# A change to a kernel

A Trainium2 kernel in raw Bass. Each change is traced through the code before it is run; then its result is given, and at the end why.

## The inputs

From the reference program:

~~~python
D_MODEL = 1024
BATCH = 1
SEQ = 1024
DEPTH = 1
DEC_BATCH = 8
DEC_SEQ = 1
PAST_LEN = 2048
PAGE_SIZE = 128
NSA_HEADS = 8
NSA_KV_HEADS = 2
NSA_GROUP = NSA_HEADS // NSA_KV_HEADS
HEAD_DIM = 64
ROPE_DIM = HEAD_DIM // 4
ROPE_THETA = 500000.0
CMP_BLOCK = 32
CMP_STRIDE = 16
SEL_BLOCK = 64
SEL_TOPN = 16
WINDOW = 512
Q_BLOCK = 128
FORCE_BONUS = 1000.0
N_NSA_ROWS = 4
DN_HEADS = 4
DN_HEAD_DIM = 128
DN_WIDTH = DN_HEADS * DN_HEAD_DIM
DN_CONV = 4
DN_CHUNK = 64
N_GROUPS = 4
EXPERTS_PER_GROUP = 8
N_EXPERTS = N_GROUPS * EXPERTS_PER_GROUP
TOP_K = 2
D_EXPERT = 512
MOE_BLOCK = 128
EPS = 1e-6
NSA_Q_COLS = NSA_HEADS * HEAD_DIM
NSA_KV_COLS = NSA_KV_HEADS * HEAD_DIM
SPLIT_SIZES = (NSA_Q_COLS,) + (NSA_KV_COLS,) * 6 + (NSA_HEADS * 3, 3 * DN_WIDTH, DN_HEADS, DN_HEADS, DN_WIDTH, D_MODEL, D_MODEL)
IN_COLS = sum(SPLIT_SIZES)
kernel_name = 'hybrid_nsa_gdn_hmoe_step'
~~~

The reference program's inputs, by name, type and shape:

~~~text
x_prompt: float32 [1, 1024, 1024]
x_sample: float32 [8, 1, 1024]
cache_nsa: float32 [1, 160, 128, 4, 2, 64]
page_table: int32 [8, 16]
state_win: float32 [1, 8, 512, 2, 2, 64]
state_dn_conv: float32 [1, 8, 3, 1536]
state_dn_S: float32 [1, 8, 4, 128, 128]
norm_mix: float32 [1, 1024]
w_in: float32 [1, 1024, 5408]
q_norm: float32 [1, 64]
k_norm: float32 [1, 3, 64]
cmp_pos: float32 [1, 2, 32, 64]
w_cmp: float32 [1, 2, 32, 64, 64]
dn_conv_w: float32 [1, 4, 1536]
dn_A_log: float32 [1, 4]
dn_dt_bias: float32 [1, 4]
dn_norm: float32 [1, 128]
w_proj_a: float32 [1, 512, 1024]
w_proj_b: float32 [1, 512, 1024]
w_out: float32 [1, 1024, 1024]
norm_ffn: float32 [1, 1024]
w_router_g: float32 [1, 1024, 4]
b_router_g: float32 [1, 4]
w_router_e: float32 [1, 1024, 32]
b_router_e: float32 [1, 32]
w_gate: float32 [1, 32, 1024, 512]
w_up: float32 [1, 32, 1024, 512]
w_down: float32 [1, 32, 512, 1024]
~~~

## The kernel

This version passes the check below. Parts that the changes do not touch are left out, as marked.

~~~python
from contextlib import ExitStack
import numpy as np
import concourse.bass as bass
from concourse import mybir
BF16 = mybir.dt.bfloat16
F32 = mybir.dt.float32
I32 = mybir.dt.int32
ALU = mybir.AluOpType
ACT = mybir.ActivationFunctionType
AX = mybir.AxisListType
P = 128
D = 1024
KD = D // P
# ... lines 14 to 16 left out
NT = TP // P
# ... lines 18 to 21 left out
NH, NKV, HD = 8, 2, 64
ROT = 8
DH, DD = 4, 128
DW = DH * DD
NE, NG, EPG = 32, 4, 8
# ... lines 27 to 35 left out
FIXED = 3
# ... lines 37 to 58 left out
RAB, RZ, RW = 1304, 1312, 1824
def constants():
    cols, where, at = [], {}, 0
# ... lines 62 to 115 left out
    def at(self, name, offset, shape, dt=F32):
        self.n += 1
        return self.nc.alloc_sbuf_tensor_at(f"{name}_{self.n}", shape, dt, offset=offset)
# ... lines 119 to 132 left out
        self.L, self.start, self.end = L, start, end
# ... lines 134 to 143 left out
A_R = A_OB + DH * TT * 4
A_RS = A_R + NT * RW * 4
A_DN = A_RS + RW * 4
A_OA = A_DN + 12 * TT * 4
# ... lines 148 to 153 left out
A_PIECE = A_R + 128
# ... lines 155 to 157 left out
def keep_awake(nc, C, bank, n):
    for i in range(n):
        nc.tensor.matmul(bank[:, 0:256], C["ident"], C["wide"], start=True, stop=True)
# ... lines 161 to 167 left out
def block_project(nc, L, PS, C, constants_in, table, x_p, x_s, norm_gain, w_in, hT, R, Rs, dnT, state_conv, conv_w, A_log, dt_bias, q_norm, k_norm, state_win, ab_p, ab_s,
# ... lines 169 to 172 left out
    with ctx:
        sem = L.signals.named("p_")
# ... lines 175 to 184 left out
        N = Region(L, A_DN, A_OA)
# ... lines 186 to 190 left out
        F = Region(L, A_FREE, A_END - 512)
# ... lines 192 to 196 left out
        gain = F("q_gain", [P, 3, HD])
# ... lines 198 to 207 left out
        for c, (pieces, at) in enumerate(loads):
# ... lines 209 to 242 left out
        def _(sp):
# ... lines 244 to 269 left out
            sp.dma_start(gain[:, 2, :], k_norm[1].unsqueeze(0).to_broadcast([P, HD])).then_inc(gain_loaded, 16)
# ... lines 271 to 284 left out
        def _(pe):
# ... lines 286 to 288 left out
                    ins = nc.tensor.transpose(PS[4][:, c * NR:(c + 1) * NR], rows[0:NR, c * P:(c + 1) * P], C["ident"][0:NR, 0:NR])
# ... lines 290 to 296 left out
                    ins = nc.tensor.transpose(PS[7][0:3 + TS, x * P:(x + 1) * P], dnT[:, 4 * j + x, TP - 3:TT], C["ident"])
# ... lines 298 to 302 left out
                    ins = nc.tensor.matmul(PS[4][0:n, 8 * t + c:8 * t + c + 1], acc[:, c % 2, t * P:t * P + n], C["ones"][:, 0:1], start=True, stop=True)
# ... lines 304 to 315 left out
                        ins = nc.tensor.transpose(out[:, t * P:(t + 1) * P], rn[:, k:k + 1].to_broadcast([P, P]), C["ident"])
                else:
                    ins = nc.tensor.transpose(out[:, 0:TS], rn[0:TS, 64 + c:65 + c].to_broadcast([TS, P]), C["ident"][0:TS, 0:TS])
                ins.then_inc(bcast_done, 1)
            def turn(t):
                pe.wait_ge(xn_ready, t + 1)
                if t >= 2:
                    pe.wait_ge(ht_done, t - 1)
                n = sizes[t]
                for k in range(KD):
                    ins = nc.tensor.transpose(PS[4 + 2 * (t % 2) + k // 4][:, (k % 4) * P:(k % 4) * P + n],
                                              xn[0:n, t % 2, k * P:(k + 1) * P], C["ident"][0:n, 0:n])
                ins.then_inc(turned, 1)
# ... lines 329 to 423 left out
        def _(pool):
            pool.wait_ge(head_loaded, 16)
            for t, n in enumerate(sizes):
                pool.wait_ge(squares_done, t + 1)
                pool.tensor_scalar(rms[0:n, t:t + 1], rms[0:n, t:t + 1], 1.0 / D, EPS, ALU.mult, ALU.add).then_inc(msq_done, 1)
# ... lines 429 to 456 left out
        def _(dve):
# ... lines 458 to 555 left out
            nc.vector.tensor_scalar(gain[:, 0, :], gain[:, 0, :], HD ** -0.5, None, ALU.mult).then_inc(gain_ready, 1)
# ... lines 557 to 574 left out
def block_delta(nc, L, PS, C, dnT, ab, S_out, s_stored):
    ctx = ExitStack()
    with ctx:
        sem = L.signals.named("g_")
        gsum_done, gcol_ready, rows_tp, grow_done, kk_done, qk_done = map(sem, ("gsum", "gcol", "rows_tp", "grow", "kk", "qk"))
# ... lines 580 to 592 left out
        B, A, low = ([t(f"{n}{i}", C4) for i in range(2)] for n in ("B", "A", "A_low"))
# ... lines 594 to 626 left out
                    ins = nc.tensor.transpose(PS[7][:, hs[h]], gcol[c % 2][:, h:h + 1].to_broadcast([P, P]), C["ident"])
# ... lines 628 to 635 left out
                    nc.tensor.transpose(PS[0][:, hs[h]], dnT[:, 4 + h, tok(c)], C["ident"])
                for h in heads:
                    ins = nc.tensor.transpose(PS[1][:, hs[h]], dnT[:, 8 + h, tok(c)], C["ident"])
# ... lines 639 to 747 left out
        def _(pool):
            def mask(c, l):
                if NL * c + l >= 2:
                    pool.wait_ge(w_done[1], NL * c + l - 1)
                nc.gpsimd.tensor_tensor(B[l % 2][:, :, :], bc64(C[f"level{LV[l]}"]), A[c % 2][:, :, :], ALU.mult).then_inc(mask_done, 1)
            def start(c):
# ... lines 754 to 756 left out
                nc.gpsimd.tensor_tensor(Bf[:, :, :], bc64(C["level1"]), A[c % 2][:, :, :], ALU.mult).then_inc(first_mask, 1)
# ... lines 758 to 782 left out
        def _(dve):
# ... lines 784 to 799 left out
            def coefficients(c):
# ... lines 801 to 806 left out
                nc.vector.tensor_tensor(A[i][dn, :, :], D1[dn, :, 64:P], beta(dn), ALU.mult).then_inc(a_ready, 1)
# ... lines 808 to 923 left out
def block_gate_compress(nc, L, PS, C, state_S, ab_s, S_out, s_stored, dnT, R, Rs, dn_norm, obT, gates_p, gates_s, qT, kT, cmp_pos, w_cmp, cpos, kv_cmp):
    ctx = ExitStack()
    with ctx:
        sem = L.signals.named("h_")
        gain_loaded, silu_done, zg_done, sq_done, ss_done, mean_done, r_done, y_done, y_tp_done, ob_act, ob_dve, dve_step = map(
            sem, ("gain", "silu", "zg", "sq", "ss", "mean", "r", "y", "y_tp", "ob_act", "ob_dve", "dve_step"))
        qk_tp_done, q_copied, k_copied = map(sem, ("qk_tp", "q_copied", "k_copied"))
# ... lines 931 to 937 left out
        T = Region(L, A_FREE, A_OS + 2048)
        sq, gain = T("h_sq", [P, 2, DH, P]), T("h_gain", [P, P])
# ... lines 940 to 947 left out
        tiles = [(dnT[:, 8:12, c * P:(c + 1) * P], R[:, c, RZ:RW].rearrange("p (h n) -> p h n", h=DH)) for c in range(NT)]
# ... lines 949 to 954 left out
        def _(sp):
# ... lines 956 to 963 left out
            sp.dma_start(gain[:, :], dn_norm.unsqueeze(0).to_broadcast([P, P])).then_inc(gain_loaded, 16)
# ... lines 965 to 1001 left out
        def _(pool):
# ... lines 1003 to 1009 left out
            for c, (o, z) in enumerate(tiles):
                pool.wait_ge(silu_done, c + 1)
                nc.gpsimd.tensor_tensor(z, z, gain[:, :].unsqueeze(1).to_broadcast([P, DH, P]), ALU.mult).then_inc(zg_done, 1)
            pool.wait_ge(silu_done, NT + 1)
            nc.gpsimd.tensor_tensor(zs[:, :], zs[:, :], gain[:, :], ALU.mult).then_inc(zg_done, 1)
# ... lines 1015 to 1017 left out
        def _(dve):
# ... lines 1019 to 1030 left out
            nc.vector.tensor_tensor(twin[:, :], C["ident"][:, 0:64], C["ident"][:, 64:P], ALU.add).then_inc(twin_ready, 1)
# ... lines 1032 to 1086 left out
        def _(pe):
            for x in range(2 * DH):
                ins = nc.tensor.transpose(PS[6][:, x * TS:(x + 1) * TS], ab_s[0:TS, 0, x:x + 1].to_broadcast([TS, P]), C["ident"][0:TS, 0:TS])
            ins.then_inc(row_done, 1)
            for c, n, x in cases:
# ... lines 1092 to 1094 left out
                    ins = nc.tensor.transpose(PS[2 * (c % 2)][:, j * P:j * P + n], x[:, j * P:(j + 1) * P], C["ident"][0:n, 0:n])
# ... lines 1096 to 1099 left out
                    ins = nc.tensor.transpose(PS[2 * (c % 2) + 1][:, j * P:j * P + n], x[:, at:at + P], C["ident"][0:n, 0:n])
                ins.then_inc(qk_tp_done, 1)
                if c == 1:
                    pe.wait_ge(pos_loaded, 16)
                    nc.tensor.transpose(PS[7][0:64, 0:64], pos[:, :], C["ident"][0:64, 0:64]).then_inc(pos_tp, 1)
# ... lines 1105 to 1111 left out
                    ins = nc.tensor.matmul(out, bv[:, h, b:b + 1].to_broadcast([P, P]), C["ident"], start=False, stop=True)
# ... lines 1113 to 1141 left out
            def turn(c):
                pe.wait_ge(y_done, c + 1)
                if c >= 4:
                    pe.wait_ge((ob_act, ob_dve)[c % 2], (c - 4) // 2 + 1)
                for h in range(DH):
                    ins = nc.tensor.transpose(turned[c % 4][:, h * P:(h + 1) * P], tiles[c][1][:, h, :], C["ident"])
                ins.then_inc(y_tp_done, 1)
# ... lines 1149 to 1162 left out
            nc.tensor.transpose(PS[3][:, 0:P], zs[:, :], C["ident"]).then_inc(y_tp_done, 1)
# ... lines 1164 to 1169 left out
def block_cmp_norm(nc, L, PS, C, k_gain, n, B, kc, kcT, base, end, bank=0, values=None):
    ctx = ExitStack()
    with ctx:
        sem = L.signals.named(f"r{B}_")
        loaded, mean_done, r_done, k_ready, tp_done, copied, dve_step = map(sem, ("loaded", "mean", "r", "k_ready", "tp", "copied", "dve_step"))
        T = Region(L, base, end)
        gain = T("r_gain", [P, HD])
# ... lines 1177 to 1182 left out
        def _(sp):
            sp.dma_start(gain[:, :], k_gain.unsqueeze(0).to_broadcast([P, HD])).then_inc(loaded, 16)
# ... lines 1185 to 1195 left out
        def _(dve):
# ... lines 1197 to 1213 left out
            for s in range(B):
                dve.wait_ge(tp_done, s + 1)
                nc.vector.tensor_copy(kcT[:, s, 0:n], PS[bank + s % 2][:, 0:n]).then_inc(copied, 1)
        @block.tensor
        def _(pe):
            pe.wait_ge(k_ready, 1)
            for s in range(B):
                if s >= 2:
                    pe.wait_ge(copied, s - 1)
                nc.tensor.transpose(PS[bank + s % 2][:, 0:n], kc[:, s, :], C["ident"][0:n, 0:n]).then_inc(tp_done, 1)
def block_attend_prompt(nc, L, PS, C, qT, kT, kcT, kv_cmp, R, gates, oaT):
# ... lines 1225 to 1227 left out
    with ctx:
        sem = L.signals.named("a_")
        masks_ready, spread_ready, s_done, max_done, exp_done, sc_ready, tp_done, act_pt, dve_pt, pv_done, fin_done, o_done, dve_step, pool_step = map(
            sem, ("masks", "spread", "s", "max", "exp", "sc", "tp", "act_pt", "dve_pt", "pv", "fin", "o", "dve_step", "pool_step"))
        T = Region(L, A_MID - 2 * TT * 4, A_OA)
# ... lines 1233 to 1261 left out
        def at(i, branch, k):
            return (CMP, SEL + k * P, WINB + (k - window(i)) * P)[branch]
# ... lines 1264 to 1287 left out
        def _(pe):
            def score(u, k):
# ... lines 1290 to 1292 left out
                for piece in seg[k]:
# ... lines 1294 to 1296 left out
                    for part in piece:
                        branch, a, k0, tiles, col = part
# ... lines 1299 to 1317 left out
            def turn(f):
                u, k, n, quad = stream[f]
                i, j = units[u]
                if f >= 2:
                    pe.wait_ge(act_pt if on_act[f - 2] else dve_pt, copied[f - 2])
                bank = PS[4 + f % 2]
                if quad is None:
                    pe.wait_ge(spread_ready, u + 1)
                    for b in range(3):
                        ins = nc.tensor.transpose(bank[:, b * P:(b + 1) * P], spread[:, b * P:(b + 1) * P], C["ident"])
                else:
                    pe.wait_ge(exp_done, piece_base[u] + len(pieces(i)[0]) if k == 0 else piece_base[u + 1])
                    for x, (branch, g, at, keys, kt) in enumerate(quad):
                        ins = nc.tensor.transpose(bank[0:keys, x * P:(x + 1) * P], Pb[u % 2][:, g, at:at + keys], C["ident"])
                ins.then_inc(tp_done, 1)
# ... lines 1333 to 1361 left out
        def copy_quad(engine, f):
            u, k, n, quad = stream[f]
            engine.wait_ge(tp_done, f + 1)
# ... lines 1365 to 1380 left out
        def _(dve):
            step = Steps(dve, dve_step)
            def maxima(u, k):
# ... lines 1384 to 1387 left out
                for piece in seg[k]:
                    dve.wait_ge(s_done, n + 1)
                    for part in piece:
                        branch, a, k0, tiles, col = part
# ... lines 1392 to 1436 left out
        def _(pool):
            def widen(u):
                pool.wait_ge(sc_ready, u + 1)
                if u:
                    pool.wait_ge(tp_done, last_of_unit[u - 1] + 1)
# ... lines 1442 to 1454 left out
        def _(act):
            def exps(u, k):
# ... lines 1457 to 1459 left out
                if u >= 2:
                    act.wait_ge(tp_done, last_of_unit[u - 2] + 1)
                    act.wait_ge(sc_ready, u - 1)
                seen = 0
                for piece in seg[k]:
# ... lines 1465 to 1468 left out
                    for part in piece:
                        branch, a, k0, tiles, col = part
# ... lines 1471 to 1491 left out
class Values:
    def __init__(self, nc, L, cache, pages):
        self.cache, self.pages = cache, pages
        self.loaded = [nc.alloc_semaphore(f"value_loaded{i}") for i in range(2)]
# ... lines 1496 to 1507 left out
def block_window_keys(nc, L, PS, C, state_win, page_table, qT, kT, gates_s, qbd, snew, g64, pages, sw, cache, stage, key_loaded):
    ctx = ExitStack()
    with ctx:
        sem = L.signals.named("w_")
        zeroed, qbd_ready, loaded, pages_loaded, other_loaded, tp_done, act_copied, dve_copied, own_done, s_done, new_done = map(
# ... lines 1513 to 1536 left out
        def _(pe):
# ... lines 1538 to 1542 left out
            for b in range(TS):
# ... lines 1544 to 1546 left out
                    ins = nc.tensor.transpose(PS[b % 4][:, t * P:(t + 1) * P], kw[:, b, t, :], C["ident"])
                ins.then_inc(tp_done, 1)
# ... lines 1549 to 1553 left out
        def _(act):
            for b in range(0, TS, 2):
                act.wait_ge(tp_done, b + 1)
                nc.scalar.copy(kwT[:, b, :], PS[b % 4]).then_inc(act_copied, 1)
        @block.vector
        def _(dve):
            for b in range(1, TS, 2):
                dve.wait_ge(tp_done, b + 1)
# ... lines 1562 to 1567 left out
def block_cache_keys(nc, L, PS, C, cache, pages, w_cmp, cpos, qbd, kcs, vcs, stage, key_loaded, values):
    ctx = ExitStack()
    with ctx:
        sem = L.signals.named("k_")
        twin_ready, w_loaded, tp_done, act_copied, dve_copied, half_done, x_act, x_dve, s_done, kv_done, c_copied = map(
# ... lines 1573 to 1577 left out
        Y = Region(L, A_DN + 36864, A_OA - 2080)
# ... lines 1579 to 1583 left out
        def copies(engine, parity, done):
            def copy(b, n):
                half, q = n // 6, n % 6
                engine.wait_ge(tp_done, QS * b + n + 1)
# ... lines 1588 to 1626 left out
        def _(sp):
            for s in range(2, len(steps)):
                if s >= 3:
                    sp.wait_ge(tp_done, 6 * (s - 2))
                load_keys(sp, cache, pages, stage, key_loaded, s)
            sp.wait_ge(tp_done, 6 * 14)
# ... lines 1633 to 1636 left out
        def _(pool):
            values.load(pool, values.pool_loaded, 0, 16)
            values.load(pool, values.pool_loaded, 64, 66)
            pool.wait_ge(tp_done, 6 * 14)
# ... lines 1641 to 1644 left out
        def _(pe):
            def turn(b, n):
                half, q = n // 6, n % 6
                s = 2 * b + half
                if q == 0:
                    pe.wait_ge(key_loaded[s % 3], 16 * HP * (s // 3 + 1))
                m = QS * b + n
                if m >= 2:
                    pe.wait_ge((act_copied, dve_copied)[m % 2], (m - 2) // 2 + 1)
                for k in range(4):
                    ins = nc.tensor.transpose(PS[4 + n % 2][:, k * P:(k + 1) * P], stage[s % 3][:, 4 * (q % 2) + k, q // 2, :], C["ident"])
                ins.then_inc(tp_done, 1)
# ... lines 1657 to 1697 left out
        def _(dve):
            nc.vector.tensor_tensor(twin[:, :], C["ident"][:, 0:64], C["ident"][:, 64:P], ALU.add).then_inc(twin_ready, 1)
# ... lines 1700 to 1704 left out
        at = (MA0, MB0)[n // 4] + 512 * h + P * (n % 4)
# ... lines 1706 to 1708 left out
        at = 512 * h + P * (n % 4)
# ... lines 1710 to 1716 left out
def block_attend_sample(nc, L, PS, C, values, state_win, kcsT, vcs, qbd, snew, g64, sw, Rs, oaT, w_in, wg, g_loaded, w_a, w_b, wp, p_loaded):
    ctx = ExitStack()
    with ctx:
        sem = L.signals.named("b_")
# ... lines 1721 to 1753 left out
        def _(pe):
# ... lines 1755 to 1760 left out
            nc.tensor.transpose(PS[7][0:NCS, 0:64], pcg[:, 0:NCS], C["ident"][0:64, 0:64]).then_inc(ct_done, 1)
# ... lines 1762 to 1767 left out
                    ins = nc.tensor.transpose(PS[4 + h][:, t * 64:(t + 1) * 64], ss[:, k * P:(k + 1) * P], C["ident"][0:64, 0:64])
                ins.then_inc(pt_done, 1)
            for t in range(NW):
                ins = nc.tensor.transpose(PS[0][:, t * 64:(t + 1) * 64], sw[:, t * P:(t + 1) * P], C["ident"][0:64, 0:64])
# ... lines 1772 to 1798 left out
                ins = nc.tensor.transpose(PS[3][:, 8 * b:8 * b + 8], osb[:, b, :], C["ident"][0:NH, 0:NH])
# ... lines 1800 to 1816 left out
        def _(dve):
# ... lines 1818 to 1843 left out
            nc.vector.tensor_scalar(pdd[:, 0, :], C["ident"][0:64, 0:64], ss[:, PAST:PAST + 1], None, ALU.mult).then_inc(pd_ready, 1)
            nc.vector.tensor_scalar(pdd[:, 1, :], C["ident"][0:64, 0:64], sw[:, WIN:WIN + 1], None, ALU.mult).then_inc(pd_ready, 1)
# ... lines 1846 to 1861 left out
def block_merge(nc, L, PS, w_in, w_a, w_b, w_out, hT, oaT, obT, mixed, wg, sg, wp, g_loaded, p_loaded, wo, wo_loaded):
    ctx = ExitStack()
    with ctx:
        sem = L.signals.named("x_")
        mm_done, snapped, sum_done, sig_done, m_done, sg_ready, sp_ready, th_ready, to_ready, pool_step = map(
            sem, ("mm", "snapped", "sum", "sig", "m", "sg_ready", "sp_ready", "th_ready", "to_ready", "pool_step"))
        T = Region(L, A_RS, A_PIECE + 16384 * 7)
# ... lines 1869 to 1872 left out
        to = T("x_to", [P, 3, 2, HALF])
# ... lines 1874 to 1883 left out
        def _(sp):
# ... lines 1885 to 1892 left out
            sp.dma_start(wo[1][:, :, :], w_out[512:D].rearrange("(k p) n -> p k n", p=P)).then_inc(wo_loaded, 16)
# ... lines 1894 to 2011 left out
def block_out(nc, L, PS, C, weights, x_p, x_s, norm_ffn, w_rg, w_re, b_rg, b_re, mixed, wo, wo_loaded, h2_rows, logits, chosen, spare, y_p, y_s):
    ctx = ExitStack()
    with ctx:
        sem = L.signals.named("o_")
        small_loaded, scaled, zeroed, zero_stored, mm_done, x1_done, sq_done, mean_done, r_done, xn_done, h2_done, tp_done, x1T_done, lg_done, lg_copied, summed, part_done, step_sem, exp_in, exp_done = map(
            sem, ("small", "scaled", "zeroed", "zero_stored", "mm", "x1", "sq", "mean", "r", "xn", "h2", "tp", "x1T", "lg", "lg_copied", "summed", "part", "step", "exp_in", "exp"))
        x_loaded = [sem("x_loaded0"), sem("x_loaded1")]
        part_copied = [sem("part_copied0"), sem("part_copied1")]
        h2_stored = [sem("h2_stored0"), sem("h2_stored1")]
        x1_stored = [sem(f"x1_stored{i}") for i in range(3)]
# ... lines 2022 to 2033 stand in the diff
        wr = Z("o_wr", [P, KD, NG + NE])
        gk = Z("o_gk", [P, KD])
        bias = Z("o_bias", [P, NG + NE])
# ... lines 2037 to 2043 stand in the diff
        open_groups, group_scratch = V2("o_open_groups", [P, ROUTED, NG]), V2("o_group_scratch", [P, ROUTED, NG])
        le, others, scratch = (V2("o_" + n, [P, ROUTED, NE]) for n in ("le", "others", "scratch"))
        SAMPLE = 4
        block = ctx.enter_context(nc.Block())
        def store(sp, s):
            t, n = tiles[s]
            sp.wait_ge(h2_done, s + 1)
            sp.dma_start(h2_rows[t * P:t * P + n, :], h2p[0:n, s % 2, :]).then_inc(h2_stored[s % 2], 16)
        @block.sync
        def _(sp):
            for s, (t, n) in enumerate(tiles):
                if s >= 2:
                    sp.wait_ge(x1_done, s - 1)
                src = x_p[0, t * P:(t + 1) * P, :] if t < NT else x_s[:, 0, :]
                sp.dma_start(x[0:n, s % 2, :], src).then_inc(x_loaded[s % 2], 16)
                if s == 0:
                    sp.wait_ge(zeroed, 1)
                    sp.dma_start(h2_rows[TT:TT + 1, :].rearrange("p (h n) -> p h n", h=2), zrow).then_inc(zero_stored, 16)
                    sp.dma_start(gain[:, :], norm_ffn.unsqueeze(0).to_broadcast([P, D])).then_inc(small_loaded, 16)
# ... lines 2063 to 2065 left out
                    sp.dma_start(bias[:, 0:NG], b_rg.unsqueeze(0).to_broadcast([P, NG])).then_inc(small_loaded, 16)
                    sp.dma_start(bias[:, NG:NG + NE], b_re.unsqueeze(0).to_broadcast([P, NE])).then_inc(small_loaded, 16)
                if s >= 1:
                    store(sp, s - 1)
# ... lines 2070 to 2091 stand in the diff
            def project_pieces(s):
                pe.wait_ge(x1_done, s - 1)
                for half in range(2):
                    for i in range(2):
# ... lines 2096 to 2099 left out
            def fold_pieces(s):
                for half in range(2):
                    pe.wait_ge(part_copied[half], 1)
                    ins = nc.tensor.matmul(PS[2 * (s % 2) + half][0:TS, :], C["fold"], parts[:, half, :], start=True, stop=True)
                ins.then_inc(mm_done, 1)
            def router(s):
                n = tiles[s][1]
                pe.wait_ge(x1T_done, s + 1)
                if s == 0:
                    pe.wait_ge(scaled, 1)
                if s >= 2:
                    pe.wait_ge(lg_copied, s - 1)
                for k in range(KD):
                    ins = nc.tensor.matmul(PS[6 + s % 2][0:n, 0:NG + NE], x1T[:, s % 2, k, 0:n], wr[:, k, :], start=(k == 0), stop=(k == KD - 1))
                ins.then_inc(lg_done, 1)
            pe.wait_ge(wo_loaded, 32)
            project(0)
# ... lines 2117 to 2136 stand in the diff
            V = nc.vector
            ids = C["eid"].unsqueeze(1)
            def first_max(x, w, n, onehot, scratch, m):
                b3 = lambda x: x[:, 0:w, :].to_broadcast([P, w, n])
# ... lines 2141 to 2145 left out
            def route(s, w):
                t = tiles[s][0]
                ts, g, e = slice(t, t + w), logits[:, t:t + w, 0:NG], logits[:, t:t + w, NG:NG + NE]
                dve.wait_ge(lg_copied, s + w)
                first_max(g, w, NG, open_groups[:, 0:w, :], group_scratch[:, 0:w, :], gmax)
                V.tensor_tensor(ga[:, ts, :], g, gmax[:, 0:w, :].to_broadcast([P, w, NG]), ALU.subtract).then_inc(exp_in, 1)
                step(V.tensor_scalar(open_groups[:, 0:w, :], open_groups[:, 0:w, :], -1.0, BIG, ALU.add, ALU.mult))
                for i in range(w):
                    ins = V.tensor_tensor(le[:, i, :].rearrange("p (g e) -> p g e", g=NG), e[:, i, :].rearrange("p (g e) -> p g e", g=NG),
                                          open_groups[:, i, :].unsqueeze(2).to_broadcast([P, NG, EPG]), ALU.add)
                step(ins)
                first_max(le[:, 0:w, :], w, NE, oh[0][:, ts, :], scratch[:, 0:w, :], m1)
                step(V.scalar_tensor_tensor(others[:, 0:w, :], oh[0][:, ts, :], -3.0 * BIG, le[:, 0:w, :], ALU.mult, ALU.add))
                first_max(others[:, 0:w, :], w, NE, oh[1][:, ts, :], scratch[:, 0:w, :], m2)
                V.tensor_tensor(ex[:, ts, :], m2[:, 0:w, :], m1[:, 0:w, :], ALU.subtract).then_inc(exp_in, 1)
                step(V.tensor_tensor(A[:, ts, :], oh[0][:, ts, :], oh[1][:, ts, :], ALU.add))
                if t == NT:
                    step(V.tensor_tensor(A[:, NT, :], A[:, NT, :], C["tokvalid"].to_broadcast([P, NE]), ALU.mult))
                for i in range(s, s + w):
                    after = tiles[i + 1][0] if i < NT else NT + 1
                    step(V.tensor_tensor(tally[:, after, :], tally[:, tiles[i][0], :], A[:, tiles[i][0], :], ALU.add))
            step(V.memset(tally[:, 0, :], 0.0))
# ... lines 2168 to 2170 left out
            def copy_logits(s):
                t, n = tiles[s]
                dve.wait_ge(lg_done, s + 1)
                nc.vector.scalar_tensor_tensor(logits[0:n, t, :], PS[6 + s % 2][0:n, 0:NG + NE], r[0:n, t:t + 1], bias[0:n, :], ALU.mult, ALU.add).then_inc(lg_copied, 1)
            dve.wait_ge(small_loaded, 96)
            nc.vector.tensor_tensor(wr[:, :, :], wr[:, :, :], gk[:, :].unsqueeze(2).to_broadcast([P, KD, NG + NE]), ALU.mult).then_inc(scaled, 1)
            for s, (t, n) in enumerate(tiles):
                dve.wait_ge(mm_done, s + 1)
                dve.wait_ge(x_loaded[s % 2], 16 * (s // 2 + 1))
                if s >= 3:
                    dve.wait_ge(sq_done, s - 2)
                    dve.wait_ge(tp_done, s - 2)
                    dve.wait_ge(x1_stored[s % 3], 16 * (s // 3))
                for half in range(2):
                    cols = slice(512 * half, 512 * half + 512)
                    ins = nc.vector.tensor_tensor(x1[0:n, s % 3, cols], PS[2 * (s % 2) + half][0:n, :], x[0:n, s % 2, cols], ALU.add)
                ins.then_inc(x1_done, 1)
                if s + 1 == SAMPLE:
# ... lines 2189 to 2204 stand in the diff
                act.wait_ge(x1_done, s + 1)
                if s >= 1:
                    act.wait_ge(sq_done, s)
                nc.scalar.activation(junk[0:n, :], x1[0:n, s % 3, :], ACT.Square, accum_out=ss[0:n, t:t + 1]).then_inc(sq_done, 1)
                act.dma_start(y_p[t * P:(t + 1) * P, :] if t < NT else y_s, x1[0:n, s % 3, :]).then_inc(x1_stored[s % 3], 16)
                if s + 1 == SAMPLE:
                    act.wait_ge(part_done, 1)
                    act.wait_ge(zero_stored, 16)
                    nc.scalar.copy(parts[:, 0, :], PS[2 * (SAMPLE % 2)][:, :]).then_inc(part_copied[0], 1)
                act.wait_ge(tp_done, s + 1)
                if s >= 2:
                    act.wait_ge(lg_done, s - 1)
                for half in range(2):
                    ins = nc.scalar.copy(x1T[:, s % 2, 4 * half:4 * half + 4, 0:n], PS[4 + half][:, :].rearrange("p (k n) -> p k n", k=4)[:, :, 0:n])
                ins.then_inc(x1T_done, 1)
            act.wait_ge(h2_done, NT + 1)
            act.dma_start(h2_rows[TP - P:TP, :], h2p[:, NT % 2, :]).then_inc(h2_stored[NT % 2], 16)
            act.wait_ge(exp_in, 2 * NT)
            nc.scalar.activation(ga[:, :, :], ga[:, :, :], ACT.Exp).then_inc(exp_done, 1)
            nc.scalar.activation(ex[:, :, :], ex[:, :, :], ACT.Exp).then_inc(exp_done, 1)
            for stored in x1_stored:
                act.wait_ge(stored, 16 * 3)
        @block.gpsimd
        def _(pool):
            pool.wait_ge(small_loaded, 96)
            for s, (t, n) in enumerate(tiles):
                pool.wait_ge(sq_done, s + 1)
# ... lines 2232 to 2242 stand in the diff
    piece = lambda name, i, k: L.at(f"f_{name}", A_PIECE + 16384 * i, [P, k, 4096 // k])
    wg, wu = ([piece(name, i, KD) for i in at] for name, at in (("wg", (4, 6, 0)), ("wu", (1, 2, 7))))
    wd = [piece("wd", i, 4) for i in (5, 3, 8)]
# ... lines 2246 to 2252 left out
    def load_up(queue, i, e, halves=(0, 1)):
        load_rows(queue, wu, w_up, i, e, u_loaded, halves)
    def load_down(queue, i, e, halves=(0, 1)):
        for h in halves:
            queue.dma_start(wd[i][:, 2 * h:2 * h + 2, :], of(w_down.rearrange("e (k p) n -> e p k n", p=P), e)[:, :, 2 * h:2 * h + 2, :].rearrange("a p k n -> (a p) k n")).then_inc(d_loaded[i][h], 16)
    return wg, wu, wd, g_loaded, u_loaded, d_loaded, load_gate, load_up, load_down
def block_experts(nc, L, PS, C, chosen, chosen_at, spare, weight, weights, h2_rows, tokens, slot_weight, blocks, start, y_p, y_s):
    ctx = ExitStack()
    with ctx:
        sem = L.signals.named("f_")
        wg, wu, wd, g_loaded, u_loaded, d_loaded, load_gate, load_up, load_down = weights
        xt_done, xT_act, xT_dve, gate_half, gate_done, up_half, up_done, silu_done, prod_done, a_done, at_done, aT_done, down_done, out_act, out_dve, gidx_ready, sidx_ready, scattered, held, order = map(
            sem, ("xt", "xT_act", "xT_dve", "gate_half", "gate", "up_half", "up", "silu", "prod", "a", "at", "aT", "down", "out_act", "out_dve", "gidx", "sidx", "scattered", "held", "order"))
        x_loaded, stored = ([sem(n + str(i)) for i in range(2)] for n in ("x_loaded", "stored"))
        NT1 = NT + 1
# ... lines 2268 to 2275 stand in the diff
        sg, a = T("f_sg", [P, 3, P]), T("f_a", [P, 3, P])
        aT = T("f_aT", [P, 3, P])
        val_at = T.start
        out = [T(f"f_out{i}", [P, D]) for i in range(2)]
# ... lines 2280 to 2283 left out
        N = lambda region, name, n: region("t_" + name, [P, NT1, n])
        Z = Region(L, A_OB + 4096, A_R)
        hot_at = Z.start
        hot, eq = Z("t_hot", [P, 2 * NT1, SLOTS]), Z("t_eq", [P, 2 * NT1, MAXBLK])
        fixed_is = L.at("t_fixed_is", hot_at, [P, FIXED, NT1, SLOTS])
        val = L.at("t_val", val_at, [P, 2 * NT1, 2, MAXBLK])
        tmp2 = L.at("t_tmp2", scratch_at, [P, NT1, NE])
        oh, A, tally, ga, ex = (chosen["first"], chosen["second"]), chosen["A"], chosen["tally"], chosen["ga"], chosen["ex"]
        jump, tmp = L.at("t_jump", chosen_at, [P, NE, len(RANK_AT)]), L.at("t_tmp", chosen_at + 4 * NE * (NT1 + 1), [P, NT1, NE])
# ... lines 2293 to 2295 left out
        O_ = Region(L, A_PIECE + 9 * 16384, chosen_at)
        far, w1, den = O_("t_far", [P, MAXBLK]), N(O_, "w1", 1), N(O_, "den", 1)
        shift, second, over, end, end2, excl = (T("t_" + n, [P, NE]) for n in ("shift", "second", "over", "end", "end2", "excl"))
        offset, fixed_at, fixed_w1, fixed_w2 = (N(T, n, FIXED) for n in ("offset", "fixed_at", "fixed_w1", "fixed_w2"))
        fixed_val, ebs = T("t_fixed_val", [P, NT1, FIXED, 2]), T("t_ebs", [P, MAXOVER])
        slotf, pos, base = N(Z, "slotf", 2), N(Z, "pos", 2), N(Z, "base", 2)
        iota = Z("t_iota", [P, SLOTS])
        b3 = lambda x, n: x.to_broadcast([P, NT1, n])
        rank = PS[7][:, 0:NT1 * NE].rearrange("p (t e) -> p t e", e=NE)
# ... lines 2305 to 2311 left out
        tiles = lambda b: 2 if short(b) else 3
        block = ctx.enter_context(nc.Block())
        def further(engine, each):
            engine.wait_ge(counted, 2)
# ... lines 2316 to 2355 left out
        def _(pool):
# ... lines 2357 to 2368 left out
            for b in range(2):
                pool.wait_ge(listed, b + 1)
                gather(b)
            for b in range(NSTEP):
                pool.wait_ge(xt_done, b + 1)
                if b + 2 < FIXED:
                    pool.wait_ge(listed, b + 3)
                elif b + 2 == FIXED:
                    pool.wait_ge(all_listed, 2)
# ... lines 2378 to 2396 left out
        def _(pe):
# ... lines 2398 to 2403 left out
                    ins = nc.tensor.transpose(PS[k // 4][:, (k % 4) * SLOTS:(k % 4) * SLOTS + slots_of(b)], x[b % 2][slots(b), k * P:(k + 1) * P], C["ident"][slots(b), slots(b)])
# ... lines 2405 to 2435 left out
            def transposes(b):
                pe.wait_ge(a_done, b + 1)
                for j in range(tiles(b)):
                    ins = nc.tensor.transpose(PS[4][:, j * P:(j + 1) * P], a[:, j, :], C["ident"])
                ins.then_inc(at_done, 1)
            def down(b):
# ... lines 2442 to 2456 left out
                for k in range(4):
# ... lines 2458 to 2461 left out
                    for t in range(2):
                        nc.tensor.matmul(PS[5][row[3], 256 * t:256 * t + 256], part(t, k), wd[w][:, k, 768:D], start=(k == 0 and t == 0), stop=(k == 3 and t == 1))
                for k in range(4):
                    for t in range(3):
                        nc.tensor.matmul(PS[6][row[t], 0:256], part(t, k), wd[w][:, k, 512:768], start=(k == 0), stop=(k == 3))
                    ins = nc.tensor.matmul(PS[6][row[3], 0:256], part(2, k), wd[w][:, k, 768:D], start=(k == 0), stop=(k == 3))
                ins.then_inc(down_done, 1)
# ... lines 2469 to 2474 stand in the diff
            for f in range(FIXED):
                pe.wait_ge(fixed_hot, f + 1)
                for t in range(NT1):
                    n = count_rows(t)
                    ins = nc.tensor.matmul(fixed_bank[f], fixed_is[0:n, f, t, :], fixed_val[0:n, t, f, :], start=(t == 0), stop=(t == NT))
                ins.then_inc(fixed_done, 1)
            def table():
                for i in range(2 * NT1):
                    n = count_rows(i // 2)
                    if i % (2 * NT1 // PARTS) == 0:
                        pe.wait_ge(hot_ready, i // (2 * NT1 // PARTS) + 1)
                    ins = nc.tensor.matmul(PS[7][0:SLOTS, 320:320 + 2 * MAXBLK], hot[0:n, i, :], val[0:n, i, :, :].rearrange("p c b -> p (c b)"), start=(i == 0), stop=(i == 2 * NT1 - 1))
                ins.then_inc(table_done, 1)
            keep_awake(nc, C, PS[6], 14)
# ... lines 2489 to 2509 left out
        def _(act):
# ... lines 2511 to 2513 left out
            def silu(b):
# ... lines 2515 to 2517 left out
                nc.scalar.activation(sg[:, 0:tiles(b), :], PS[2][:, 0:P * tiles(b)].rearrange("p (j n) -> p j n", n=P), ACT.Silu).then_inc(silu_done, 1)
            def copy_out(b, par, count):
# ... lines 2520 to 2527 left out
                nc.scalar.copy(out[par][row[1], 768:D], PS[5][row[3], 256:512]).then_inc(out_act, 1)
            act.wait_ge(iota_done, 1)
            nc.scalar.copy(iota[:, :], PS[2][:, 0:SLOTS]).then_inc(iota_ready, 1)
            act.wait_ge(fixed_weights, FIXED)
            for j in range(3):
                ins = nc.scalar.copy(slot_weight[SLOTS:P, 0:FIXED, j], slot_weight[32 * j:32 * j + 32, 0:FIXED, j])
            ins.then_inc(fixed_spread, 1)
# ... lines 2535 to 2558 left out
        def _(dve):
# ... lines 2560 to 2564 left out
            def weighted(b, weight):
                dve.wait_ge(silu_done, b + 1)
                dve.wait_ge(up_done, b + 1)
                n = tiles(b)
# ... lines 2569 to 2571 left out
            def copy_out(b, par, count):
# ... lines 2573 to 2575 left out
                if short(b):
                    nc.vector.tensor_copy(out[par][slots(b), 512:D], PS[6][SHORT:P, :]).then_inc(out_dve, 1)
                    return
                nc.vector.tensor_copy(out[par][slots(b), 512:768], PS[6][slots(b), 0:256])
                nc.vector.tensor_copy(out[par][row[2], 768:D], PS[6][row[3], 0:256]).then_inc(out_dve, 1)
            def copies(b):
                dve.wait_ge(at_done, b + 1)
                nc.vector.tensor_copy(aT[:, 0:tiles(b), :], PS[4][:, 0:P * tiles(b)].rearrange("p (j n) -> p j n", n=P)).then_inc(aT_done, 1)
# ... lines 2584 to 2587 left out
            step(V.tensor_tensor(weight[:, :, 1], weight[:, :, 0], ex[:, :, 0], ALU.mult))
            step(V.tensor_scalar(offset[:, :, :], A[:, :, 0:FIXED], -4096.0, 4096.0, ALU.mult, ALU.add))
            V.tensor_copy(fixed_val[:, :, :, 0], C["tok"].rearrange("p (t k) -> p t k", k=2)[:, :, 0:1].to_broadcast([P, NT1, FIXED]))
# ... lines 2591 to 2598 stand in the diff
            V.memset(tokens[:, MAXBLK:MAXBLK + 2, 0], TT)
            V.memset(tokens[:, MAXBLK:MAXBLK + 2, 1], TS)
# ... lines 2601 to 2606 stand in the diff
                dve.wait_ge(fixed_done, f + 1)
                V.tensor_scalar(tokens[slot, f:f + 1, 0], fixed_bank[f][:, 0:1], float(TT), None, ALU.add).then_inc(listed, 1)
                step(V.tensor_scalar(far[slot, f:f + 1], fixed_bank[f][:, 0:1], float(-TS), 4096.0, ALU.is_lt, ALU.mult))
                step(V.scalar_tensor_tensor(tokens[slot, f:f + 1, 1], fixed_bank[f][:, 0:1], float(TS), far[slot, f:f + 1], ALU.add, ALU.add))
                V.tensor_copy(slot_weight[slot, f, :], fixed_bank[f][:, 1:2].to_broadcast([SLOTS, 3])).then_inc(fixed_weights, 1)
            fixed_list(0)
            def places():
# ... lines 2614 to 2624 left out
                V.tensor_copy(start[:, 0:FIXED], C["eid"][:, 0:FIXED])
# ... lines 2626 to 2630 left out
            def rooms():
                step(V.tensor_scalar(room[:, :], brief[:, :], float(SHORT - SLOTS), float(SLOTS), ALU.mult, ALU.add))
                step(V.tensor_tensor(room[:, :], room[:, :], most[:, :], ALU.add))
                step(V.memset(room[:, 0:FIXED], float(SLOTS)))
# ... lines 2635 to 2669 left out
            def overflow(cur):
                step(V.tensor_tensor(eb[:, :, :], cur[:, :].unsqueeze(1).to_broadcast([P, MAXOVER, NE]), C["blkid"][:, 0:MAXOVER].unsqueeze(2).to_broadcast([P, MAXOVER, NE]), ALU.is_le))
                step(V.tensor_reduce(ebs[:, :], eb[:, :, :], AX.X, ALU.add))
                V.tensor_scalar(blocks[0:1, NE:NE + MAXOVER], ebs[0:1, :], float(NE - 1), None, ALU.min).then_inc(counted, 1)
                V.tensor_scalar(blocks[0:1, NE + MAXOVER:NE + MAXOVER + 1], cur[0:1, NE - 1:NE], float(NSTEP), None, ALU.add).then_inc(counted, 1)
            def list_others():
                dve.wait_ge(table_done, 1)
                at = PS[7][slot, 320:320 + 2 * MAXBLK]
                V.tensor_scalar(tokens[slot, FIXED:MAXBLK, 0], at[:, FIXED:MAXBLK], float(TT), None, ALU.add).then_inc(all_listed, 1)
                step(V.tensor_scalar(far[slot, FIXED:MAXBLK], at[:, FIXED:MAXBLK], float(-TS), 4096.0, ALU.is_lt, ALU.mult))
                V.scalar_tensor_tensor(tokens[slot, FIXED:MAXBLK, 1], at[:, FIXED:MAXBLK], float(TS), far[slot, FIXED:MAXBLK], ALU.add, ALU.add).then_inc(all_listed, 1)
                V.tensor_copy(slot_weight[slot, FIXED:MAXBLK, :], at[:, MAXBLK + FIXED:2 * MAXBLK].unsqueeze(2).to_broadcast([SLOTS, MAXBLK - FIXED, 3])).then_inc(weights_copied, 1)
# ... lines 2682 to 2689 left out
            dve.wait_ge(fixed_spread, 1)
# ... lines 2691 to 2715 left out
def build(nc, I, O):
    L = Layout(nc)
    whole = nc.alloc_psum_tensor("psum", [P, 4096], F32)
    PS = [whole[:, 512 * i:512 * i + 512] for i in range(8)] + [whole[:, :]]
    table = L.at("constants", A_CONST, [P, CONST.shape[1]])
    C = {name: table[:, a:a + n] for name, (a, n) in WHERE.items()}
    C["wide"] = table[:, 0:256]
    hT = L.at("hT", A_HT, [P, KD, TT])
    R = L.at("R", A_R, [P, NT, RW])
# ... lines 2725 to 2757 left out
    g_loaded, p_loaded = ([nc.alloc_semaphore(f"{n}_loaded{i}") for i in range(2)] for n in ("g", "p"))
# ... lines 2759 to 2797 left out
    ins = {n: nc.dram_tensor(n, a.shape, mybir.dt.from_np(a.dtype), kind="ExternalInput").ap() for n, a in arrays.items()}
# ... lines 2799 to 2802 left out
~~~

## The check

Each version is built for the chip and then run in the instruction-level simulator with its race detector on. The run must end, and the outputs must be finite and agree with the reference within bounds. A version can fail by a data race, a semaphore race, a deadlock, NaN or inf, wrong values, a read of memory that it has not written, or a refusal by the build. The simulator fills memory that was never written with NaN and refuses most reads of bytes that still belong to an earlier tile.

## Change 1, to the kernel above

~~~diff
--- before.py
+++ after.py
@@ -2022,12 +2022,11 @@
         Y = Region(L, A_HT, A_CONST)
         x = Y("o_x", [P, 2, D])
         junk = Y("o_junk", [P, D])
-        h2 = Y("o_h2", [P, 2, D])
+        h2p = Y("o_h2p", [P, 2, D])
         x1T = Y("o_x1T", [P, 2, KD, P])
         gain = Y("o_gain", [P, D])
         load_gate, load_up, load_down = weights[6:]
         x1 = L.at("o_x1", A_OB + 4096, [P, 3, D])
-        h2p = L.at("o_h2p", A_PIECE + 32768, [P, 2, D])
         Z = Region(L, A_RS, A_PIECE + 65536)
         parts = Z("o_parts", [P, 2, 512])
         zrow = parts[0:1, :, :]
@@ -2037,7 +2036,7 @@
         by_row = lambda x: x.rearrange("p (k j r) -> p k r j", k=KD // 2, r=2)
         ss, mean, r = Z("o_ss", [P, 16]), Z("o_mean", [P, 16]), Z("o_r", [P, 16])
         tiles = [(t, P) for t in range(4)] + [(NT, TS)] + [(t, P) for t in range(4, NT)]
-        ROUTED = 2
+        ROUTED = 1
         V2 = Region(L, spare, A_OB + 4096)
         oh, A, tally, ga, ex = (chosen["first"], chosen["second"]), chosen["A"], chosen["tally"], chosen["ga"], chosen["ex"]
         gmax, index, m1, m2 = (V2("o_" + n, [P, ROUTED, 1]) for n in ("gmax", "index", "m1", "m2"))
@@ -2070,22 +2069,32 @@
                 if s in (2, 3, 4, 5):
                     (load_gate, load_up, load_down, load_gate)[s - 2](sp, s // 5, s // 5)
             sp.wait_ge(mm_done, NT + 1)
+            load_up(sp, 1, 1)
             load_gate(sp, 2, 2)
             load_up(sp, 2, 2)
             load_down(sp, 2, 2)
+            sp.wait_ge(lg_copied, NT + 1)
+            sp.wait_ge(zero_stored, 16)
+            load_down(sp, 1, 1)
             sp.wait_ge(h2_stored[0], 16 * 5)
             sp.wait_ge(h2_stored[1], 16 * 4)
-            sp.wait_ge(zero_stored, 16)
-            load_up(sp, 1, 1)
-            sp.wait_ge(lg_copied, NT + 1)
-            load_down(sp, 1, 1)
         @block.tensor
         def _(pe):
+            def turn(s):
+                n = tiles[s][1]
+                pe.wait_ge(x1_done, s + 1)
+                if s >= 1:
+                    pe.wait_ge(x1T_done, s)
+                for k in range(KD):
+                    ins = nc.tensor.transpose(PS[4 + k // 4][:, (k % 4) * P:(k % 4) * P + n], x1[0:n, s % 3, k * P:(k + 1) * P], C["ident"][0:n, 0:n])
+                ins.then_inc(tp_done, 1)
             def project(s):
                 t = tiles[s][0]
                 if s >= 2:
                     pe.wait_ge(x1_done, s - 1)
                 for half in range(2):
+                    if half and s >= 1:
+                        turn(s - 1)
                     for k in range(KD):
                         ins = nc.tensor.matmul(PS[2 * (s % 2) + half][:, :], mixed[k][:, t * P:t * P + P], wo[k // 4][:, k % 4, 512 * half:512 * half + 512], start=(k == 0), stop=(k == KD - 1))
                 ins.then_inc(mm_done, 1)
@@ -2117,20 +2126,17 @@
             for s, (t, n) in enumerate(tiles):
                 if s + 1 == SAMPLE:
                     project_pieces(s + 1)
+                    turn(s)
+                    fold_pieces(s + 1)
                 elif s + 1 < len(tiles):
                     project(s + 1)
-                pe.wait_ge(x1_done, s + 1)
-                if s >= 1:
-                    pe.wait_ge(x1T_done, s)
-                for k in range(KD):
-                    ins = nc.tensor.transpose(PS[4 + k // 4][:, (k % 4) * P:(k % 4) * P + n], x1[0:n, s % 3, k * P:(k + 1) * P], C["ident"][0:n, 0:n])
-                ins.then_inc(tp_done, 1)
-                if s + 1 == SAMPLE:
-                    fold_pieces(s + 1)
-                if s >= 1:
-                    router(s - 1)
+                else:
+                    turn(s)
+                if s < NT:
+                    router(s)
+            keep_awake(nc, C, PS[0], 2)
             router(NT)
-            keep_awake(nc, C, PS[0], 12)
+            keep_awake(nc, C, PS[0], 14)
         @block.vector
         def _(dve):
             step = Steps(dve, step_sem)
@@ -2189,16 +2195,19 @@
                     dve.wait_ge(part_done, 2)
                     dve.wait_ge(zero_stored, 16)
                     nc.vector.tensor_copy(parts[:, 1, :], PS[2 * (SAMPLE % 2) + 1][:, :]).then_inc(part_copied[1], 1)
+                if s >= 1:
+                    copy_logits(s - 1)
                 dve.wait_ge(r_done, s + 1)
                 if s >= 2:
-                    dve.wait_ge(h2_done, s - 1)
-                nc.vector.tensor_scalar(h2[0:n, s % 2, :], x1[0:n, s % 3, :], r[0:n, t:t + 1], None, ALU.mult).then_inc(xn_done, 1)
-                if s >= 2:
-                    copy_logits(s - 2)
-                    route(s - 2, 1)
-            copy_logits(NT - 1)
+                    dve.wait_ge(h2_stored[s % 2], 16 * (s // 2))
+                for i in range(2):
+                    ins = nc.vector.scalar_tensor_tensor(h2p[0:n, s % 2, :].rearrange("p (k r j) -> p k r j", k=KD // 2, r=2)[:, :, i, :], by_row(x1[0:n, s % 3, :])[:, :, i, :],
+                                                         r[0:n, t:t + 1], by_row(gain[0:n, :])[:, :, i, :], ALU.mult, ALU.mult)
+                ins.then_inc(h2_done, 1)
+                if s >= 1:
+                    route(s - 1, 1)
             copy_logits(NT)
-            route(NT - 1, 2)
+            route(NT, 1)
         @block.scalar
         def _(act):
             for s, (t, n) in enumerate(tiles):
@@ -2232,11 +2241,6 @@
                 nc.gpsimd.tensor_scalar(mean[0:n, t:t + 1], ss[0:n, t:t + 1], 1.0 / D, EPS, ALU.mult, ALU.add).then_inc(mean_done, 1)
                 pool.wait_ge(mean_done, s + 1)
                 nc.gpsimd.tensor_tensor(r[0:n, t:t + 1], mean[0:n, t:t + 1], C["mhalf"][0:n, 0:1], ALU.pow).then_inc(r_done, 1)
-                pool.wait_ge(xn_done, s + 1)
-                if s >= 2:
-                    pool.wait_ge(h2_stored[s % 2], 16 * (s // 2))
-                nc.gpsimd.tensor_tensor(h2p[0:n, s % 2, :].rearrange("p (k r j) -> p k r j", k=KD // 2, r=2), by_row(h2[0:n, s % 2, :]), by_row(gain[0:n, :]),
-                                        ALU.mult).then_inc(h2_done, 1)
 def expert_weights(L, w_gate, w_up, w_down):
     sem = L.signals.named("f_")
     g_loaded, u_loaded, d_loaded = ([[sem(f"{n}{i}_{h}") for h in range(2)] for i in range(3)] for n in ("g_loaded", "u_loaded", "d_loaded"))
@@ -2268,8 +2272,8 @@
         PARTS = 3
         step_sem, rank_done, iota_done, iota_ready, hot_ready, table_done, weights_copied, weights_spread = map(
             sem, ("step", "rank", "iota", "iota_ready", "hot_ready", "table", "weights_copied", "weights_spread"))
-        fixed_hot, fixed_done, listed, fixed_weights, fixed_spread, all_listed, counted = map(
-            sem, ("fixed_hot", "fixed_done", "listed", "fixed_weights", "fixed_spread", "all_listed", "counted"))
+        fixed_rank, fixed_hot, fixed_done, listed, fixed_weights, fixed_spread, all_listed, counted = map(
+            sem, ("fixed_rank", "fixed_hot", "fixed_done", "listed", "fixed_weights", "fixed_spread", "all_listed", "counted"))
         T = Region(L, A_HT, A_CONST)
         x = [T(f"f_x{i}", [P, D]) for i in range(2)]
         xT = [T(f"f_xT{i}", [P, KD, SLOTS]) for i in range(2)]
@@ -2469,6 +2473,8 @@
             cols = lambda x: x.rearrange("p t e -> p (t e)")
             count_rows = lambda t: P if t < NT else TS
             nc.tensor.matmul(PS[2][:, 0:P], C["ones"], C["strictT"], start=True, stop=True).then_inc(iota_done, 1)
+            nc.tensor.matmul(PS[6][:, 256:256 + FIXED * NT1], C["strictT"], A[:, :, 0:FIXED], start=True, stop=False)
+            nc.tensor.matmul(PS[6][:, 256:256 + FIXED * NT1], C["ones"], tally[:, 0:NT1, 0:FIXED], start=False, stop=True).then_inc(fixed_rank, 1)
             nc.tensor.matmul(PS[7][:, 0:NE * NT1], C["strictT"], cols(A[:, :, :]), start=True, stop=False)
             nc.tensor.matmul(PS[7][:, 0:NE * NT1], C["ones"], cols(tally[:, 0:NT1, :]), start=False, stop=True)
             nc.tensor.matmul(PS[7][:, NE * NT1:NE * NT1 + NE], C["ones"], tally[:, NT1, :], start=True, stop=True).then_inc(rank_done, 1)
@@ -2591,8 +2597,8 @@
             step(V.tensor_tensor(fixed_w1[:, :, :], oh[0][:, :, 0:FIXED], b3(weight[:, :, 0:1], FIXED), ALU.mult))
             step(V.tensor_tensor(fixed_w2[:, :, :], oh[1][:, :, 0:FIXED], b3(weight[:, :, 1:2], FIXED), ALU.mult))
             step(V.tensor_tensor(fixed_val[:, :, :, 1], fixed_w1[:, :, :], fixed_w2[:, :, :], ALU.add))
-            dve.wait_ge(rank_done, 1)
-            step(V.tensor_tensor(fixed_at[:, :, :], rank[:, :, 0:FIXED], offset[:, :, :], ALU.add))
+            dve.wait_ge(fixed_rank, 1)
+            step(V.tensor_tensor(fixed_at[:, :, :], PS[6][:, 256:256 + FIXED * NT1].rearrange("p (t e) -> p t e", e=FIXED), offset[:, :, :], ALU.add))
             dve.wait_ge(iota_ready, 1)
             for f in range(FIXED):
                 V.tensor_tensor(fixed_is[:, f, :, :], iota[:, :].unsqueeze(1).to_broadcast([P, NT1, SLOTS]), fixed_at[:, :, f:f + 1].to_broadcast([P, NT1, SLOTS]), ALU.is_equal).then_inc(fixed_hot, 1)
@@ -2601,6 +2607,7 @@
             step(V.tensor_scalar(second[:, :], C["eid"], -1.0, float(NE), ALU.mult, ALU.add))
             step(V.tensor_scalar(second[:, 0:FIXED], C["eid"][:, 0:FIXED], -1e6, -1e6, ALU.mult, ALU.add))
             V.tensor_scalar(blk128[:, :], C["blkid"], float(SLOTS), None, ALU.mult)
+            dve.wait_ge(rank_done, 1)
             step(V.tensor_copy(count[:, :], PS[7][:, NE * NT1:NE * NT1 + NE]))
             slot = slice(0, SLOTS)
             def fixed_list(f):
~~~

### Trace

1. The hunks in order.
   - Buffers in `block_out`: `h2` goes, and `h2p` moves from `A_PIECE + 32768` into `Y`, `[P, 2, D]` in both cases. `ROUTED` goes 2 to 1.
   - `sp` tail: `load_up(1,1)` comes earlier, and `load_down(1,1)` now waits `lg_copied` and `zero_stored` only.
   - PE: `turn(s)` is factored out and runs inside `project`. `router(s)` follows in the same trip. `keep_awake` writes PS[0].
   - DVE: `copy_logits(s-1)`, a direct write of `h2p` with `h2_done`, `route(s-1, 1)`, and finally `route(NT, 1)`.
   - Pool: the `h2p` product and its `xn_done` and `h2_stored` waits go.
   - `block_experts`: new `fixed_rank`, two matmuls into PS[6] columns 256 to 282, `fixed_at` read from there, and the `rank_done` wait moved before the `count` copy.

2. Space. `h2p` takes the place of `h2` in `Y` at the same 8192 bytes per partition, so the later offsets in `Y` stay put. `ROUTED = 1` only shrinks `V2`. No sum is needed.

3. Does `load_up(sp, 1, 1)` hit a live buffer? `wu[1]` is piece 2, bytes `A_PIECE + 32768` to `+49152`. The old tenant `h2p` has left. `Z` starts at `A_RS = A_R + 8*1824*4 = A_PIECE + 58240`, above that piece. The load stays behind `mm_done >= 9`, so all projections have finished. No printed tenant conflicts.

4. Does `load_down(sp, 1, 1)` overwrite `Z` too early? `wd[1]` is piece 3, `+49152` to `+65536`, which covers `Z`. Its last readers are `router(NT)` (`wr`) and `copy_logits(NT)` (`r`, `bias`). The new `h2p` instruction for s=8 reads `r` earlier on the same FIFO Vector queue. `lg_copied >= 9` comes after all of them, and `zero_stored` covers `zrow`. This closes.

5. Is the new `h2p` write legal and ordered? Each operand is `[n, 4, 128]`: the output has contiguous j, while `x1` and `gain` have step 2. All are in SBUF, and `r[0:n, t:t+1]` is a pointer scalar. The value is x1 * r * gain, as before. `gain` is covered by `small_loaded >= 96` on DVE. `x1` goes through `x1_done`, Square, `sq_done`, `mean_done` and `r_done` back to DVE, so its RAW is ordered.
   - Reuse: s=2 waits `h2_stored[0] >= 16` (store 0), s=3 waits `[1] >= 16`, and s=8 waits `[0] >= 64` (stores 0, 2, 4, 6). Store s-1 is issued in `sp` trip s after `h2_done >= s`. Totals are 5 and 4 stores, matching `sp`'s 80 and 64.
   - Each next store on a semaphore is issued after DVE has waited out the previous one. No semaphore race.

6. Can the new PE order deadlock? PE runs `project(0)`. Trip s=0 is `project(1)`, with `turn(0)` between halves, waiting `x1_done >= 1`. DVE gives that from `mm_done >= 1`. `router(0)` waits `x1T_done >= 1` and `scaled`.
   - DVE trip 1 waits `mm_done >= 2`, writes x1, then `copy_logits(0)` waits `lg_done >= 1`, which `router(0)` supplies without needing DVE trip 1.
   - Middle trip s=3: `project_pieces(4)`, `turn(3)`, `fold_pieces(4)`, `router(3)`. DVE trip 3 supplies x1 and `part_copied[1]`, then `copy_logits(2)` needs `router(2)`, already issued. ACT trip 3 copies `parts` half 0 before waiting `tp_done >= 4`, and that order also fits.
   - Last trip s=8: `turn(8)`, then after the loop `keep_awake` on PS[0] and `router(8)`. Bank 0's reader is the x1 add of s=8, closed by `turn(8)` waiting `x1_done >= 9`.
   - `router(s)` for s >= 2 waits `lg_copied >= s-1`, given in DVE trip s-1. No cycle.

7. Do all nine tiles get routed, and does the counting downstream fit? Each `route` call increments `exp_in` twice: on the `ga` subtract and on the `ex` subtract.
   - Old code: `route(s-2, 1)` for s=2 to 8 is 7 calls, plus `route(NT-1, 2)`, 8 calls and 16 increments. ACT's `act.wait_ge(exp_in, 2 * NT)` is 16, exactly the total.
   - New code: `route(s-1, 1)` for s=1 to 8 is 8 calls, plus `route(NT, 1)`, 9 calls and 18 increments. The ACT line is unchanged and still waits for 16.

8. What does ACT do at 16? The sixteenth increment is the `ex` subtract of `route(7, 1)`, tile index 7, t=6. ACT then runs `nc.scalar.activation(ga[:, :, :], ga[:, :, :], ACT.Exp)` and the same over all of `ex`. Both cover t=7, the column of `tiles[8] = (7, P)`.
   - DVE writes `ga[:, 7:8, :]` and `ex[:, 7:8, :]` only in `route(8, 1)`, after `copy_logits(8)` and `first_max`.
   - Could another wait order them? ACT's preceding waits are `h2_done >= 9`, met before `route(7)`, and its own earlier copies. Nothing in printed `route` waits for `exp_done`. The later `x1_stored` waits come after the Exps. The accesses are ACT read and write against DVE write, unordered in both directions.

9. Is this perhaps only a stale-data fault? On a likely schedule ACT reads column 7 before DVE writes it, so the bytes are either old contents of that area or unwritten. Who used the area of `chosen` before is in omitted lines. The missing order itself holds on every schedule.

10. `fixed_rank` in PS[6]: the group opens with start=True and closes before DVE reads. The later `keep_awake(nc, C, PS[6], 14)` writes bank 6. Can it collide with the `fixed_at` read? PE first waits `fixed_hot` for f=0 to 2, issued after `fixed_at`, so that bank use is ordered. The output has 27 columns, and `A[:, :, 0:FIXED]` gives 9*3 = 27 moving elements with strided columns. The `rank_done` wait still precedes the `count` copy.

11. Weighing: moved buffers, store counts, PE order and PS[6] close. The `exp_in` threshold of 16 against 18 increments leaves the last tile's `ga` and `ex` unprotected on every schedule. An uninitialised read, NaN or wrong values could follow, but the race is the certain fault. The forecast is a data race between ACT's Exp and DVE's `route(NT, 1)`.

Verdict before the run: it fails with a data race (chance of passing: 4 in 100).

### Result

The version read memory that it had not written, or went out of bounds.

~~~text
RuntimeError: Attempt to read data for sbuf tensor c_ga_204_18785 (id: 209) accessed memory that's potentially conflicting with
  - ab_p_6_54 (line 118, 
~~~

## Trying a fix

Steps 7 to 9 found this: the sixteenth `exp_in` lets the `Exp` over `c_ga_204_18785` read the last tile's column, where bytes likely still belong to `ab_p_6_54`. The message is cut after `line 118,`. The wait must cover nine `route` calls; no other printed place counts `exp_in`.

~~~diff
--- before.py
+++ after.py
@@ -2229,5 +2229,5 @@
             act.wait_ge(h2_done, NT + 1)
             act.dma_start(h2_rows[TP - P:TP, :], h2p[:, NT % 2, :]).then_inc(h2_stored[NT % 2], 16)
-            act.wait_ge(exp_in, 2 * NT)
+            act.wait_ge(exp_in, 2 * NT + 2)
             nc.scalar.activation(ga[:, :, :], ga[:, :, :], ACT.Exp).then_inc(exp_done, 1)
             nc.scalar.activation(ex[:, :, :], ex[:, :, :], ACT.Exp).then_inc(exp_done, 1)
~~~

With 18 awaited, both `Exp` instructions follow the `ga` and `ex` subtracts of `route(NT, 1)`, so every column is written. The Vector queue reaches that call without waiting for `exp_done`, and the Scalar copies it needs come earlier, so no cycle arises. The run stopped before `block_experts`, so a fault around `fixed_rank` in PS[6] could still be hidden; the printed waits order that bank, and a pass is likely. Chance of passing: 85 in 100.

The patched version passed the check.

The pass confirms that awaiting all 18 `exp_in` increments before the first Exp removes the fault; the patched version was not run on a chip. The Exp over `ga` needs only the seventeenth increment and the Exp over `ex` the eighteenth; one wait serves both, as it did before the change. The patch gives up no part of the change. `fixed_rank` and the moved `rank_done` wait passed with the rest, but no run tested those hunks alone.

## Why change 1 failed

A wait for at least a count must reach the last increment whose work the reader needs, and must not ask for more than can come. Before the change eight `route` calls gave exactly the 16 awaited; splitting the last call of width 2 made them nine.

A chip would be harmed: the engines are ordered only by semaphores, so Exp would likely act on old bytes, and DVE would later leave the last tile's `ga` and `ex` without Exp, giving wrong gate weights (not run).

The trace in hindsight. Steps 7 to 9 found the cause, and step 9 rightly said that ACT likely reads column 7 before DVE writes it. Step 11 chose the wrong report: it put the race above the unwritten read because the order is missing on every schedule. What went unchecked was which report the checker meets first.

The printed order shows it. After the sixteenth increment DVE still has the `A` and `tally` adds of `route(7, 1)`, the wait and copy of `copy_logits(NT)` and the `first_max` on the group logits before its write of `ga[:, 7:8, :]`. None of ACT's other printed waits before Exp needs any of that DVE work, so the printed order lets the read come before any write of column 7, and the message and the passing patch bear out that it did. The simulator refuses such a read where the bytes still belong to an earlier tile, here `ab_p_6_54`; bytes that were never written would have held NaN. The lines that place `chosen` are left out, so the trace could not tell which of the two, but either is a fault of the read.

The race of step 8 is the same missing order, not a second fault; the patched version lacks it, since its wait covers all 18 increments.

To carry over. When a change alters how often a function is called, recount every semaphore that the function increments against the waits on it elsewhere. If the wait is now short and the consumer reads the whole buffer, check whether the last slice has any earlier write under that name: if it has none and its writer stands well behind the released read, expect an unwritten read before a race report.
